# A change to a kernel

A Trainium2 kernel in Tile for eight cores. Each change is traced through the code before it is run; then its result is given, and at the end why.

## The inputs

From the reference program:

~~~python
D_MODEL = 1024
BATCH = 1
SEQ = 2048
DEPTH = 1
HEAD_A = 64
N_HEADS_A = 8
C_A = N_HEADS_A * HEAD_A
R_DECAY = 64
R_ICLR = 64
R_VRES = 32
GN_EPS = HEAD_A * 1e-5
C_B = 512
CONV_W = 3
C_C = 512
POOL_WINDOWS = (2, 4, 8, 16)
N_POOL_GROUPS = 4
G_C = C_C // N_POOL_GROUPS
N_BRANCH = 3
BRANCH_W = 512
NORM_EPS = 1e-6
N_RWKV_IN = 4 * C_A + R_DECAY + R_ICLR
N_CONV_IN = 4 * C_B
N_POOL_IN = 2 * C_C
N_GATE_IN = N_BRANCH * D_MODEL
N_IN = N_RWKV_IN + N_CONV_IN + N_POOL_IN + N_GATE_IN
kernel_name = 'hybrid_rwkv7_shortconv_pool_gated_parallel'
_drawn_inputs = setup_float32
def setup_float32(seed: int = 0) -> dict:
    key = jax.random.key(0)
    ks = iter(jax.random.split(key, 32))
    nrm = lambda shape, scale: scale * jax.random.normal(next(ks), shape, jnp.float32)
    uni = lambda shape, lo, hi: jax.random.uniform(next(ks), shape, jnp.float32, lo, hi)
    L = DEPTH
    Lv = DEPTH - 1
    return {
        'x': nrm((BATCH, SEQ, D_MODEL), 1.0),
        'pre_norm_w': 1.0 + nrm((L, D_MODEL), 0.1),
        'post_norm_w': 1.0 + nrm((L, D_MODEL), 0.1),
        'w_in': nrm((L, D_MODEL, N_IN), D_MODEL ** -0.5),
        'mu_shift': uni((L, N_RWKV_IN), 0.0, 1.0),
        'rwkv_w0': uni((L, C_A), -6.0, -1.0),
        'rwkv_w_up': nrm((L, R_DECAY, C_A), 0.1 * R_DECAY ** -0.5),
        'rwkv_a0': nrm((L, C_A), 0.1),
        'rwkv_a_up': nrm((L, R_ICLR, C_A), R_ICLR ** -0.5),
        'rwkv_k_k': 0.85 + nrm((L, C_A), 0.05),
        'rwkv_k_a': 1.0 + nrm((L, C_A), 0.05),
        'rwkv_r_k': nrm((L, N_HEADS_A, HEAD_A), 0.1),
        'rwkv_gn_w': 1.0 + nrm((L, C_A), 0.1),
        'rwkv_gn_b': nrm((L, C_A), 0.02),
        'vres_down': nrm((Lv, D_MODEL, R_VRES), D_MODEL ** -0.5),
        'vres_mu': uni((Lv, R_VRES), 0.0, 1.0),
        'vres_v0': nrm((Lv, C_A), 0.1),
        'vres_up': nrm((Lv, R_VRES, C_A), R_VRES ** -0.5),
        'conv_w': nrm((L, CONV_W, C_B), CONV_W ** -0.5),
        'pool_w': nrm((L, N_POOL_GROUPS, G_C, G_C), G_C ** -0.5),
        'pool_scale': 1.0 + nrm((L, C_C), 0.1),
        'w_branch': nrm((L, N_BRANCH, BRANCH_W, D_MODEL), BRANCH_W ** -0.5),
        'w_out': nrm((L, D_MODEL, D_MODEL), D_MODEL ** -0.5),
    }
def setup_float32(seed=0):
    import zlib
    import numpy as np
    out = dict(_drawn_inputs(seed))
    spreads = {}
    factors = {'rwkv_w_up': 33.002, 'rwkv_a0': 4.165, 'rwkv_k_k': 8.262, 'rwkv_gn_b': 7.843}
    for name, (base, spread) in spreads.items():
        noise = np.random.default_rng([zlib.crc32(name.encode()), seed]).standard_normal(out[name].shape)
        drawn = base * np.exp(spread * noise) if base else spread * noise
        out[name] = __import__('jax').numpy.asarray(drawn.astype(out[name].dtype))
    for name, factor in factors.items():
        out[name] = (out[name] * factor).astype(out[name].dtype)
    return out
def setup_inputs():
    return {k: jnp.asarray(v).astype(jnp.bfloat16) for k, v in setup_float32(0).items()}
~~~

## The kernel

This version passes the check below. Parts that the changes do not touch are left out, as marked.

~~~python
import numpy as np
import ml_dtypes
import concourse.bass as bass
import concourse.tile as tile
from concourse import mybir
F32 = mybir.dt.float32
BF = mybir.dt.bfloat16
ACT = mybir.ActivationFunctionType
OP = mybir.AluOpType
AX = mybir.AxisListType
NT = 256
HALO = 16
NTH = NT + HALO
D = 1024
KT = 8
L = 128
DEC = float(np.exp(-0.5) / 2.0)
GN_EPS = 64 * 1e-5
LEVELS = (1, 2, 4, 8, 16, 32, 64)
WINS = (2, 4, 8, 16)
C_CONV = 2176
C_POOL = C_CONV + 2048
# ... lines 23 to 25 left out
def _tables():
    bf = ml_dtypes.bfloat16
    ident = np.eye(128, dtype=np.float32)
    i = np.arange(128)
    j = np.arange(128)[:, None]
    incl = (i[None, :] >= j).astype(np.float32)
    strict = (i[None, :] > j).astype(np.float32)
    same = ((i[None, :] // 64) == (j // 64)).astype(np.float32)
    cen = ident - same / 64.0
    ind = np.zeros((128, 2), np.float32)
    ind[:64, 0] = 1
    ind[64:, 1] = 1
# ... lines 38 to 44 stand in the diff
    t = np.arange(16) + 1
    for g, w in enumerate(WINS):
        core[0, 1 + g * 16:1 + (g + 1) * 16] = w / np.minimum(t, w)
    return np.ascontiguousarray(early), np.ascontiguousarray(late), core
def kernel(tc: tile.TileContext, ins: dict, outs: list) -> None:
    nc = tc.nc
    out = outs[0]
# ... lines 52 to 54 left out
    late_d = nc.inline_tensor(late_np, name="ltab")
# ... lines 56 to 61 left out
    with (
        tc.tile_pool(name="const", bufs=1) as cp,
        tc.tile_pool(name="wts", bufs=5) as wp,
        tc.tile_pool(name="main", bufs=1) as mp,
        tc.tile_pool(name="work", bufs=3) as kp,
        tc.tile_pool(name="pm", bufs=3, space=bass.MemoryType.PSUM) as pm,
        tc.tile_pool(name="pr", bufs=5, space=bass.MemoryType.PSUM) as pr,
        tc.manual_schedule(engines={mybir.EngineType.PE}),
    ):
        xt = cp.tile([128, 2, D], BF, name="xt")
        xh = cp.tile([HALO, D], BF, name="xh")
        etab = cp.tile([128, early_np.shape[1]], BF, name="etab_s")
        rows = cp.tile([128, 128], BF, name="rows")
        rows2 = cp.tile([128, 128], BF, name="rows2")
# ... lines 76 to 84 stand in the diff
                src = ins[nm][0]
                if nm in ("rwkv_r_k", "conv_w"):
                    src = src.rearrange("a b -> (a b)")
# ... lines 88 to 108 stand in the diff
        i64 = etab[:, 384:448]
        ind = etab[:, 448:450]
        mask4 = ltab[:, 0:512]
        lvm = [ltab[:, 512 + 128 * i:640 + 128 * i] for i in range(7)]
        wdad_w = cp.tile([128, KT, 128], BF, name="wdad_w")
# ... lines 114 to 121 stand in the diff
            for i in range(2):
                worder.append(f"g{n}{i}")
                wsrc[worder[-1]] = w_in[:, :, C_GATE + n * 1024 + i * 512:C_GATE + n * 1024 + (i + 1) * 512]
        for n in (1, 2, 0):
            worder.append(f"br{n}")
            wsrc[worder[-1]] = w_br[n]
        for i in range(2):
            worder.append(f"o{i}")
# ... lines 130 to 132 left out
        def load_to(n):
            while state["n"] < min(n, len(worder)):
                nm = worder[state["n"]]
                t = wp.tile([128, 4, 1024] if nm.startswith("br") else [128, KT, 512], BF, name="wt", tag="wt")
                if state["n"] < 1:
                    for q in range(4):
                        nc.sync.dma_start(out=t[:, 2 * q:2 * q + 2, :], in_=wsrc[nm][:, 2 * q:2 * q + 2, :])
                else:
                    nc.sync.dma_start(out=t[:], in_=wsrc[nm])
                wt[nm] = t
                state["n"] += 1
# ... lines 144 to 150 stand in the diff
        nc.gpsimd.memset(ones[:], 1.0)
        def rsqrt(dst, src, scale, eps, n, parts=128):
            nc.gpsimd.tensor_scalar(dst, src, scale, eps, OP.mult, OP.add)
            nc.gpsimd.tensor_tensor(dst, dst, neghalf[0:parts, 0:n], OP.pow)
        hT = cp.tile([128, KT, NTH], BF, name="hT")
        ss = cp.tile([128, 3], F32, name="ss")
        rs = cp.tile([128, 3], F32, name="rs")
        dg = cp.tile([128, 2, 128], BF, name="dg")
# ... lines 159 to 167 stand in the diff
            nc.vector.tensor_scalar(dg[:, t, :], ident, rs[:, t:t + 1], None, OP.mult)
        nc.scalar.activation(junk[0:HALO, :], xh[:], ACT.Square, accum_out=ss[0:HALO, 2:3])
        rsqrt(rs[0:HALO, 2:3], ss[0:HALO, 2:3], 1.0 / D, 1e-6, 1, HALO)
        nc.vector.tensor_scalar(dgh[:], ident[0:HALO, 0:HALO], rs[0:HALO, 2:3], ctab[0:HALO, 0:1], OP.mult, OP.mult)
        pcol = lambda nm, i=0: par[:, off[nm] + i:off[nm] + i + 1]
        for t in range(2):
            for kp_ in range(2):
# ... lines 175 to 178 left out
                for k4 in range(4):
                    k = kp_ * 4 + k4
                    dst = hT[:, k, HALO + t * 128:HALO + (t + 1) * 128]
                    if k4 % 2:
                        nc.vector.tensor_scalar(dst, pt[:, k4, :], pcol("pre_norm_w", k), None, OP.mult)
                    else:
                        nc.scalar.activation(dst, pt[:, k4, :], ACT.Copy, scale=pcol("pre_norm_w", k))
            if t == 0:
                pth = pr.tile([128, KT, HALO], F32, name="pth", tag="pr")
                for k in range(KT):
                    nc.tensor.matmul(pth[:, k, :], lhsT=xh[:, k * 128:(k + 1) * 128], rhs=dgh[:], start=True, stop=True)
# ... lines 190 to 196 stand in the diff
        w0h = lambda i: der[:, 17 + i:18 + i]
        a0h = lambda i: der[:, 21 + i:22 + i]
        kkh_s = lambda i: der[:, 25 + i:26 + i]
        ka2 = lambda i: der[:, 29 + i:30 + i]
        ka1 = lambda i: der[:, 33 + i:34 + i]
        def proj(dst, w, c0, lead):
            for k in range(KT):
                nc.tensor.matmul(dst, lhsT=w[:, k, c0:c0 + 128], rhs=hT[:, k, HALO - lead:NTH],
                                 start=(k == 0), stop=(k == KT - 1))
        def pmt_():
            return pm.tile([128, 512], F32, name="ps", tag="pm")
        def shifted(dst, w, c0, mi):
            ps = pmt_()
            proj(ps[:, 0:NT + 1], w, c0, 1)
            tmp = kp.tile([128, NT], F32, name="tmp", tag="tmp")
            nc.scalar.activation(tmp[:], ps[:, 1:NT + 1], ACT.Copy, scale=omm(mi))
            nc.vector.scalar_tensor_tensor(dst, ps[:, 0:NT], pcol("mu_shift", mi), tmp[:], OP.mult, OP.add)
        y_a = mp.tile([128, 4, NT], BF, name="y_a")
        y_b = mp.tile([128, 4, NT], BF, name="y_b")
        y_c = mp.tile([128, 4, NT], BF, name="y_c")
        sza = mp.tile([128, 4, NT], BF, name="sza")
        tg = [mp.tile([128, KT, NT], BF, name=f"tg{n}") for n in range(3)]
# ... lines 219 to 342 stand in the diff
        wa = rp.tile([128, NT], BF, name="wa")
        shifted(wa[:], wdad_w, 0, 16)
        nc.scalar.activation(wa[0:64, :], wa[0:64, :], ACT.Tanh)
        Qc = rp.tile([128, 4, NT], F32, name="Qc", tag="s4a")
        ta = rp.tile([128, 4, NT], BF, name="ta", tag="ta")
        kk = rp.tile([128, 4, NT], BF, name="kk", tag="kk")
        rr = rp.tile([128, 4, NT], BF, name="rr", tag="rr")
        vv = rp.tile([128, 4, NT], BF, name="vv", tag="vv")
        eP = rp.tile([128, 4, 2, L + 1], BF, name="eP")
        em = rp.tile([128, 4, NT], BF, name="em", tag="em")
        nc.gpsimd.memset(eP[:, :, :, 0:1], 1.0)
        shifted(kk[:, 0, :], W("k"), 0, 4)
        for ct in range(4):
            ps = pmt_()
            nc.tensor.matmul(ps[:, 0:NT], lhsT=upad[:, 0, ct * 128:(ct + 1) * 128], rhs=wa[:], start=True, stop=True)
            nc.tensor.matmul(ps[:, NT:2 * NT], lhsT=upad[:, 1, ct * 128:(ct + 1) * 128], rhs=wa[:], start=True, stop=True)
            th = kp.tile([128, NT], F32, name="th", tag="tmp")
            nc.scalar.activation(th[:], ps[:, 0:NT], ACT.Tanh, scale=0.5, bias=w0h(ct))
# ... lines 361 to 439 stand in the diff
        R = [rp.tile([128, 8, 128], BF, name=f"R{c}") for c in range(2)]
        def transposes(src, dst):
            if dst is V:
                for c in range(2):
                    tp = pr.tile([128, 512], F32, name="tpv", tag="pr")
                    for ct in range(4):
                        nc.tensor.matmul(tp[:, ct * 128:(ct + 1) * 128], lhsT=vv[:, ct, c * L:(c + 1) * L], rhs=cen, start=True, stop=True)
                    nc.scalar.copy(V[:, c, :], tp[:])
                return
            tp = pr.tile([128, 2, 512], BF, name="tp", tag="pr")
            for c in range(2):
                for ct in range(4):
                    s_ = src[:, ct, c, 0, :] if dst is None else src[:, ct, c * L:(c + 1) * L]
                    nc.tensor.transpose(tp[:, c, ct * 128:(ct + 1) * 128], s_, ident)
            if dst is None:
                for c in range(2):
                    nc.scalar.copy(R[c][:, :, 0:64], tp[:, c, :].rearrange("p (h d) -> p h d", d=64))
            else:
# ... lines 458 to 479 stand in the diff
                    for u in range(8):
                        nc.tensor.matmul(p1[:, u, :], lhsT=TT[c][:, u, :], rhs=half(X[c][:], s, 0)[:, u], start=True, stop=True)
                    nc.scalar.copy(half(T[c][:], s, 0), v4(p1[:], s))
                p2 = pr.tile([128, 8, 64], F32, name="p2", tag="pr")
# ... lines 484 to 492 stand in the diff
                pb = pr.tile([128, 2, NT], F32, name="pb", tag="pr")
                for j in range(2):
                    nc.tensor.matmul(pb[:, j, :], lhsT=blkr[:, cp2 * 2 + j, :], rhs=rk[:, cp2 * 2 + j, :], start=True, stop=True)
                nc.vector.tensor_tensor(bvv[:, cp2 * 2:cp2 * 2 + 2, :], vv[:, cp2 * 2:cp2 * 2 + 2, :], pb[:], OP.mult)
        WU = [rp.tile([128, 8, 128], BF, name=f"WU{c}", tag=("bt", "kt")[c]) for c in range(2)]
        for c in range(2):
            pa = pr.tile([128, 8, 64], F32, name="pa", tag="pr")
# ... lines 500 to 518 left out
        for c in range(2):
            pn = pr.tile([128, 4, 128], F32, name="pn", tag="pr")
            for h in range(8):
                ct, p0 = h // 2, (h % 2) * 64
                hs = slice(h * 64, (h + 1) * 64)
# ... lines 524 to 531 left out
        for e in range(2):
            p0 = e * 64
            pc = pr.tile([128, 4, 128], F32, name="pc", tag="pr")
            sl = slice(p0, p0 + 64)
# ... lines 536 to 543 left out
            inc = cc.remote_dma_broadcast_einops(Fall[:], Fm[:].rearrange("p a b -> p (a b)"), remote_sem=recv, repeat="R p f -> S p R f")
            cc.wait_inc(recv, inc, acquire=[Fall[:]])
        bonus()
        Qt = rp.tile([128, 2, 4, 128], BF, name="Qt", tag="kh")
        for c in range(2):
            pq = pr.tile([128, 4, 128], F32, name="pq", tag="pr")
            for h in range(8):
# ... lines 551 to 562 stand in the diff
        nc.vector.tensor_copy(Sall[:, 1], Fv[:, 0, :, 64:128])
        for r in range(1, 7):
            for e in range(2):
                sl = slice(e * 64, e * 64 + 64)
                pc = pr.tile([128, 4, 64], F32, name="pc2", tag="pr")
# ... lines 568 to 574 stand in the diff
        nc.gpsimd.memset(Sbd[:], 0.0)
        for e in range(2):
            sl = slice(e * 64, e * 64 + 64)
            nc.vector.tensor_copy(Sbd[sl, 0, :, e, :], Sin[sl])
            pc = pr.tile([128, 4, 64], F32, name="pc3", tag="pr")
            for ct in range(4):
                nc.tensor.matmul(pc[sl, ct, :], lhsT=MT[sl, 0, ct, :], rhs=Sin[sl, ct, :], start=True, stop=True)
# ... lines 582 to 585 left out
        for c in range(2):
            py = pr.tile([128, 512], F32, name="py", tag="pr")
            for h in range(8):
                hs = slice(h * 64, (h + 1) * 64)
# ... lines 590 to 593 left out
                                 start=False, stop=(ct == 3), skip_group_check=True)
            gq = rp.tile([128, 8], F32, name="gq", tag="gq", bufs=2)
            y2 = rp.tile([128, 512], F32, name="y2", tag=("sq", "kkh")[c])
            yn = rp.tile([128, 512], BF, name="yn", tag="yn", bufs=2)
            nc.scalar.activation(y2[:], py[:], ACT.Square)
            nc.vector.tensor_reduce(gq[:], g8(y2[:]), axis=AX.X, op=OP.add)
# ... lines 600 to 618 stand in the diff
            for t in range(2):
                pss = []
                sso = gp.tile([128, 2], F32, name=f"sso{t}")
                for i in range(2):
                    ps = pm.tile([128, 512], F32, name="ps", tag="pm")
                    pss.append(ps)
                    for k in range(KT):
# ... lines 626 to 642 left out
~~~

## The check

Each version is built for the chip and then run in the instruction-level simulator with its race detector on. The run must end, and the outputs must be finite and agree with the reference within bounds. A version can fail by a data race, a semaphore race, a deadlock, NaN or inf, wrong values, a read of memory that it has not written, or a refusal by the build. The simulator fills memory that was never written with NaN and refuses most reads of bytes that still belong to an earlier tile. Tile gives a tile its slot at its first write; tiles of one tag take their slots in the order in which the code first writes them, while other ready work may be reordered; a deadlock over slots is found when the kernel is built. The race detector takes semaphore waits and drains, with what follows from them, as order. Queue order serves between TensorE's matmuls and transposes, except in the row-tile case below; on another engine it does not order a compute instruction's write after an earlier compute instruction's read, whatever the distance. It also counts as data races, when nothing orders them, two engines on one PSUM bank and 32-partition quadrant, reads included; two matmuls from different row tiles of one tiling mode into one bank and quadrant; and two Pool instructions in which different Q7 cores both read or both write the same 16 partitions, the cores being counted from each operand's start partition. A wait on an engine's compute instruction covers its earlier compute instructions. Most reads of SBUF or PSUM bytes last written under another tensor's name are refused, padding included.

## Change 1, to the kernel above

~~~diff
--- before.py
+++ after.py
@@ -38,7 +38,7 @@
     i64 = np.concatenate([np.eye(64), np.eye(64)], axis=0)
     early = np.concatenate([ident, cen, same, i64, ind], axis=1).astype(bf)
     mask4 = np.concatenate([np.ones((128, 128), np.float32), incl, strict, incl], axis=1)
-    lv = [(((i // s) % 2 == 1)[None, :] & ((j // s) == (i // s)[None, :] - 1)).astype(np.float32) for s in LEVELS]
+    lv = [(((j // s) % 2 == 1) & ((i // s)[None, :] == (j // s) - 1)).astype(np.float32) for s in LEVELS]
     late = np.concatenate([mask4] + lv, axis=1).astype(bf)
     core = np.ones((8, 1 + 4 * 16), np.float32)
     core[0, 0] = 0.0
@@ -76,9 +76,9 @@
         ctab = cp.tile([128, 65], F32, name="ctab_s")
         ltab = cp.tile([128, late_np.shape[1]], BF, name="ltab_s")
         upad = cp.tile([128, 2, 512], BF, name="upad")
-        nc.vector.memset(rows[:], 0.0)
-        nc.vector.memset(rows2[:], 0.0)
         nc.vector.memset(upad[:], 0.0)
+        poolw = cp.tile([128, 4, 128], BF, name="poolw")
+        pnw = cp.tile([128, D], BF, name="pnw")
         off = {}
         def load_rows(tile_, base, spec, eng):
             for nm, n in spec:
@@ -88,21 +88,15 @@
                 eng.dma_start(out=tile_[base:base + n, :], in_=src.rearrange("(n p) -> n p", p=128))
                 off[nm] = base
                 base += n
+            return base
         nc.sync.dma_start(out=xt[:, 0, :], in_=x[bass.ds(pid * NT, 128), :])
         nc.sync.dma_start(out=xt[:, 1, :], in_=x[bass.ds(pid * NT + 128, 128), :])
         nc.scalar.dma_start(out=etab[:], in_=early_d[:, :])
-        load_rows(rows, 0, [("pre_norm_w", 8), ("mu_shift", 17)], nc.scalar)
+        n1 = load_rows(rows, 0, [("pre_norm_w", 8), ("mu_shift", 17), ("rwkv_w0", 4), ("rwkv_a0", 4), ("rwkv_k_k", 4), ("rwkv_k_a", 4)], nc.scalar)
         nc.gpsimd.dma_start(out=xh[:], in_=x[bass.ds((pid * NT + (2048 - HALO)) % 2048, HALO), :])
         nc.gpsimd.dma_start(out=ctab[:], in_=core_d[bass.ds(pid, 1), :].to_broadcast([128, 65]))
-        load_rows(rows, 25, [("rwkv_w0", 4), ("rwkv_a0", 4), ("rwkv_k_k", 4), ("rwkv_k_a", 4)], nc.gpsimd)
         nc.gpsimd.dma_start(out=upad[0:64, 0, :], in_=ins["rwkv_w_up"][0])
         nc.gpsimd.dma_start(out=upad[64:128, 1, :], in_=ins["rwkv_a_up"][0])
-        load_rows(rows2, 0, [("rwkv_r_k", 4), ("rwkv_gn_w", 4), ("rwkv_gn_b", 4), ("conv_w", 12), ("pool_scale", 4)], nc.gpsimd)
-        nc.gpsimd.dma_start(out=ltab[:], in_=late_d[:, :])
-        poolw = cp.tile([128, 4, 128], BF, name="poolw")
-        nc.gpsimd.dma_start(out=poolw[:], in_=ins["pool_w"][0].rearrange("g c d -> c g d"))
-        pnw = cp.tile([128, D], BF, name="pnw")
-        nc.gpsimd.dma_start(out=pnw[:], in_=ins["post_norm_w"][0:1, :].to_broadcast([128, D]))
         ident = etab[:, 0:128]
         cen = etab[:, 128:256]
         same = etab[:, 256:384]
@@ -114,8 +108,8 @@
         nc.sync.dma_start(out=wdad_w[:], in_=w_in[:, :, 2048:2176])
         wsrc = {}
         worder = []
-        for nm, c0 in (("k", 512), ("r", 0), ("v", 1024), ("b", C_CONV), ("c", C_CONV + 512), ("u", C_CONV + 1024),
-                       ("cz", C_CONV + 1536), ("z", 1536), ("pu", C_POOL), ("pz", C_POOL + 512)):
+        for nm, c0 in (("k", 512), ("r", 0), ("v", 1024), ("b", C_CONV), ("c", C_CONV + 512), ("z", 1536),
+                       ("u", C_CONV + 1024), ("cz", C_CONV + 1536), ("pu", C_POOL), ("pz", C_POOL + 512)):
             worder.append(nm)
             wsrc[nm] = w_in[:, :, c0:c0 + 512]
         for n in (1, 2, 0):
@@ -144,7 +138,15 @@
         def W(nm):
             load_to(worder.index(nm) + 5)
             return wt[nm]
-        W("k")
+        load_to(2)
+        n2_ = load_rows(rows2, 0, [("rwkv_r_k", 4), ("rwkv_gn_w", 4), ("rwkv_gn_b", 4), ("conv_w", 12), ("pool_scale", 4)], nc.sync)
+        for nm in ("rwkv_r_k", "rwkv_gn_w", "rwkv_gn_b", "conv_w", "pool_scale"):
+            off[nm] += 128
+        load_to(3)
+        nc.sync.dma_start(out=ltab[:], in_=late_d[:, :])
+        load_to(5)
+        nc.sync.dma_start(out=poolw[:], in_=ins["pool_w"][0].rearrange("g c d -> c g d"))
+        nc.sync.dma_start(out=pnw[:], in_=ins["post_norm_w"][0:1, :].to_broadcast([128, D]))
         neghalf = cp.tile([128, 16], F32, name="neghalf")
         nc.gpsimd.memset(neghalf[:], -0.5)
         ones = cp.tile([128, 128], F32, name="ones")
@@ -159,9 +161,9 @@
         dgh = cp.tile([HALO, HALO], BF, name="dgh")
         junk = kp.tile([128, D], BF, name="junk", tag="junk", bufs=1)
         ps = pr.tile([128, 128], BF, name="ps", tag="pr")
-        nc.tensor.transpose(ps[:], rows[:], ident)
+        nc.tensor.transpose(ps[:, 0:n1], rows[0:n1, :], ident[0:n1, 0:n1])
         par = cp.tile([128, 256], F32, name="par")
-        nc.vector.tensor_copy(par[:, 0:128], ps[:])
+        nc.vector.tensor_copy(par[:, 0:n1], ps[:, 0:n1])
         for t in range(2):
             nc.scalar.activation(junk[:], xt[:, t, :], ACT.Square, accum_out=ss[:, t:t + 1])
             rsqrt(rs[:, t:t + 1], ss[:, t:t + 1], 1.0 / D, 1e-6, 1)
@@ -190,7 +192,8 @@
                 nc.vector.tensor_tensor(hT[:, :, 0:HALO], pth[:], par[:, 0:8].unsqueeze(2).to_broadcast([128, KT, HALO]), OP.mult)
         der = cp.tile([128, 40], F32, name="der")
         nc.vector.tensor_scalar(der[:, 0:17], par[:, off["mu_shift"]:off["mu_shift"] + 17], -1.0, 1.0, OP.mult, OP.add)
-        nc.vector.tensor_scalar(der[:, 17:29], par[:, off["rwkv_w0"]:off["rwkv_w0"] + 12], 0.5, None, OP.mult)
+        nc.vector.tensor_scalar(der[:, 17:25], par[:, off["rwkv_w0"]:off["rwkv_w0"] + 8], 0.5, None, OP.mult)
+        nc.vector.tensor_scalar(der[:, 25:29], par[:, off["rwkv_k_k"]:off["rwkv_k_k"] + 4], -1.0, None, OP.mult)
         nc.vector.tensor_scalar(der[:, 29:33], par[:, off["rwkv_k_a"]:off["rwkv_k_a"] + 4], 0.5, None, OP.mult)
         nc.vector.tensor_scalar(der[:, 33:37], par[:, off["rwkv_k_a"]:off["rwkv_k_a"] + 4], -0.5, 1.0, OP.mult, OP.add)
         omm = lambda i: der[:, i:i + 1]
@@ -219,124 +222,128 @@
         mg = mp.tile([128, KT, NT], BF, name="mg")
         bs = mp.tile([128, 4, NT], BF, name="bs")
         cs = mp.tile([128, 4, NT + 2], BF, name="cs")
+        ga = mp.tile([128, 4, NT], BF, name="ga")
         def silu2(dst, src):
             tz_ = kp.tile([128, NT], BF, name="tz_", tag="tzb", bufs=2)
             nc.scalar.activation(tz_[:], src, ACT.Tanh, scale=0.5)
             nc.vector.scalar_tensor_tensor(dst, tz_[:], 1.0, src, OP.add, OP.mult)
+        def gproj(dst, w, c0, lead):
+            for k in range(KT):
+                nc.tensor.matmul(dst, lhsT=w[:, k, c0:c0 + 128], rhs=hT[:, k, HALO - lead:NTH],
+                                 start=(k == 0), stop=(k == KT - 1))
+                if k % 4 == 3:
+                    yield 0.53
         def f_b(j):
-            def f():
-                w = W("b")
-                p = pmt_()
-                for e in range(2):
-                    proj(p[:, e * NT:(e + 1) * NT], w, (2 * j + e) * 128, 0)
-                nc.scalar.copy(bs[:, 2 * j:2 * j + 2, :].rearrange("p a t -> p (a t)"), p[:])
-            return f
+            w = W("b")
+            p = pmt_()
+            for e in range(2):
+                yield from gproj(p[:, e * NT:(e + 1) * NT], w, (2 * j + e) * 128, 0)
+            nc.scalar.copy(bs[:, 2 * j:2 * j + 2, :].rearrange("p a t -> p (a t)"), p[:])
         def f_c(ct):
-            def f():
-                p = pmt_()
-                proj(p[:, 0:NT + 2], W("c"), ct * 128, 2)
-                nc.scalar.copy(cs[:, ct, :], p[:, 0:NT + 2])
-            return f
+            p = pmt_()
+            yield from gproj(p[:, 0:NT + 2], W("c"), ct * 128, 2)
+            nc.scalar.copy(cs[:, ct, :], p[:, 0:NT + 2])
         def f_u(ct):
-            def f():
-                p = pmt_()
-                proj(p[:, 0:NT + 2], W("u"), ct * 128, 2)
-                cu = kp.tile([128, NT + 2], BF, name="cu", tag="cu", bufs=2)
-                nc.vector.tensor_tensor(cu[:], cs[:, ct, :], p[:, 0:NT + 2], OP.mult)
-                yv = kp.tile([128, NT], F32, name="yv", tag="yv", bufs=2)
-                nc.scalar.activation(yv[:], cu[:, 0:NT], ACT.Copy, scale=pcol("conv_w", ct))
-                nc.vector.scalar_tensor_tensor(yv[:], cu[:, 1:NT + 1], pcol("conv_w", 4 + ct), yv[:], OP.mult, OP.add)
-                nc.vector.scalar_tensor_tensor(yv[:], cu[:, 2:NT + 2], pcol("conv_w", 8 + ct), yv[:], OP.mult, OP.add)
-                nc.gpsimd.tensor_tensor(bs[:, ct, :], yv[:], bs[:, ct, :], OP.mult)
-            return f
+            p = pmt_()
+            yield from gproj(p[:, 0:NT + 2], W("u"), ct * 128, 2)
+            cu = kp.tile([128, NT + 2], BF, name="cu", tag="cu", bufs=2)
+            nc.vector.tensor_tensor(cu[:], cs[:, ct, :], p[:, 0:NT + 2], OP.mult)
+            yv = kp.tile([128, NT], F32, name="yv", tag="yv", bufs=2)
+            nc.scalar.activation(yv[:], cu[:, 0:NT], ACT.Copy, scale=pcol("conv_w", ct))
+            nc.vector.scalar_tensor_tensor(yv[:], cu[:, 1:NT + 1], pcol("conv_w", 4 + ct), yv[:], OP.mult, OP.add)
+            nc.vector.scalar_tensor_tensor(yv[:], cu[:, 2:NT + 2], pcol("conv_w", 8 + ct), yv[:], OP.mult, OP.add)
+            nc.gpsimd.tensor_tensor(bs[:, ct, :], yv[:], bs[:, ct, :], OP.mult)
         def f_cz(ct):
-            def f():
-                p = pmt_()
-                proj(p[:, 0:NT], W("cz"), ct * 128, 0)
-                sz = kp.tile([128, NT], BF, name="sz", tag="szb", bufs=2)
-                silu2(sz[:], p[:, 0:NT])
-                nc.gpsimd.tensor_tensor(y_b[:, ct, :], bs[:, ct, :], sz[:], OP.mult)
-            return f
-        zz = {}
+            p = pmt_()
+            yield from gproj(p[:, 0:NT], W("cz"), ct * 128, 0)
+            sz = kp.tile([128, NT], BF, name="sz", tag="szb", bufs=2)
+            silu2(sz[:], p[:, 0:NT])
+            nc.gpsimd.tensor_tensor(y_b[:, ct, :], bs[:, ct, :], sz[:], OP.mult)
         def f_z(ct):
-            def f():
-                z_ = kp.tile([128, NT], BF, name="zz", tag="zzb", bufs=2)
-                shifted(z_[:], W("z"), ct * 128, 12 + ct)
-                tz_ = kp.tile([128, NT], BF, name="tz_", tag="tzb", bufs=2)
-                nc.scalar.activation(tz_[:], z_[:], ACT.Tanh, scale=0.5)
-                nc.vector.scalar_tensor_tensor(sza[:, ct, :], tz_[:], 1.0, z_[:], OP.add, OP.mult)
-            return f
-        pooled = {}
+            z_ = kp.tile([128, NT], BF, name="zz", tag="zzb", bufs=2)
+            ps = pmt_()
+            yield from gproj(ps[:, 0:NT + 1], W("z"), ct * 128, 1)
+            tmp = kp.tile([128, NT], F32, name="tmp", tag="tmp")
+            nc.scalar.activation(tmp[:], ps[:, 1:NT + 1], ACT.Copy, scale=omm(12 + ct))
+            nc.vector.scalar_tensor_tensor(z_[:], ps[:, 0:NT], pcol("mu_shift", 12 + ct), tmp[:], OP.mult, OP.add)
+            tz_ = kp.tile([128, NT], BF, name="tz_", tag="tzb", bufs=2)
+            nc.scalar.activation(tz_[:], z_[:], ACT.Tanh, scale=0.5)
+            nc.vector.scalar_tensor_tensor(sza[:, ct, :], tz_[:], 1.0, z_[:], OP.add, OP.mult)
+            nc.scalar.activation(ga[:, ct, :], sza[:, ct, :], ACT.Copy, scale=pcol("rwkv_gn_w", ct))
         def f_pu(g):
-            def f():
-                p = pmt_()
-                proj(p[:, 0:NTH], W("pu"), g * 128, HALO)
-                us = kp.tile([128, NTH], F32, name="us", tag="us", bufs=2)
-                nc.scalar.copy(us[:], p[:, 0:NTH])
-                cur, w, lo = us, 1, 0
-                while w < WINS[g]:
-                    nx = kp.tile([128, NTH], F32, name="nx", tag="nx", bufs=2)
-                    lo += w
-                    nc.gpsimd.tensor_tensor(nx[:, lo:NTH], cur[:, lo:NTH], cur[:, lo - w:NTH - w], OP.add)
-                    cur, w = nx, w * 2
-                nc.gpsimd.tensor_tensor(cur[:, HALO:2 * HALO], cur[:, HALO:2 * HALO], ctab[:, 1 + g * 16:17 + g * 16], OP.mult)
-                nc.vector.scalar_tensor_tensor(y_c[:, g, :], cur[:, HALO:NTH], 1.0 / WINS[g], us[:, HALO:NTH], OP.mult, OP.subtract)
-            return f
+            p = pmt_()
+            yield from gproj(p[:, 0:NTH], W("pu"), g * 128, HALO)
+            us = kp.tile([128, NTH], F32, name="us", tag="us", bufs=2)
+            nc.scalar.copy(us[:], p[:, 0:NTH])
+            cur, w, lo = us, 1, 0
+            while w < WINS[g]:
+                nx = kp.tile([128, NTH], F32, name="nx", tag="nx", bufs=2)
+                lo += w
+                nc.gpsimd.tensor_tensor(nx[:, lo:NTH], cur[:, lo:NTH], cur[:, lo - w:NTH - w], OP.add)
+                cur, w = nx, w * 2
+            nc.gpsimd.tensor_tensor(cur[:, HALO:2 * HALO], cur[:, HALO:2 * HALO], ctab[:, 1 + g * 16:17 + g * 16], OP.mult)
+            nc.vector.scalar_tensor_tensor(y_c[:, g, :], cur[:, HALO:NTH], 1.0 / WINS[g], us[:, HALO:NTH], OP.mult, OP.subtract)
         def f_pz(g):
-            def f():
-                p = pmt_()
-                proj(p[:, NT:2 * NT], W("pz"), g * 128, 0)
-                nc.tensor.matmul(p[:, 0:NT], lhsT=poolw[:, g, :], rhs=y_c[:, g, :], start=True, stop=True)
-                sz = kp.tile([128, NT], BF, name="sz", tag="szb", bufs=2)
-                silu2(sz[:], p[:, NT:2 * NT])
-                nc.vector.scalar_tensor_tensor(y_c[:, g, :], p[:, 0:NT], pcol("pool_scale", g), sz[:], OP.mult, OP.mult)
-            return f
+            p = pmt_()
+            yield from gproj(p[:, NT:2 * NT], W("pz"), g * 128, 0)
+            nc.tensor.matmul(p[:, 0:NT], lhsT=poolw[:, g, :], rhs=y_c[:, g, :], start=True, stop=True)
+            sz = kp.tile([128, NT], BF, name="sz", tag="szb", bufs=2)
+            silu2(sz[:], p[:, NT:2 * NT])
+            nc.vector.scalar_tensor_tensor(y_c[:, g, :], p[:, 0:NT], pcol("pool_scale", g), sz[:], OP.mult, OP.mult)
         def f_g(n, i, j):
-            def f():
-                w = W(f"g{n}{i}")
-                p = pmt_()
-                proj(p[:, 0:NT], w, j * 256, 0)
-                proj(p[:, NT:2 * NT], w, j * 256 + 128, 0)
-                nc.scalar.activation(tg[n][:, i * 4 + j * 2:i * 4 + j * 2 + 2, :].rearrange("p a t -> p (a t)"), p[:], ACT.Tanh, scale=0.5)
-            return f
+            w = W(f"g{n}{i}")
+            p = pmt_()
+            yield from gproj(p[:, 0:NT], w, j * 256, 0)
+            yield from gproj(p[:, NT:2 * NT], w, j * 256 + 128, 0)
+            nc.scalar.activation(tg[n][:, i * 4 + j * 2:i * 4 + j * 2 + 2, :].rearrange("p a t -> p (a t)"), p[:], ACT.Tanh, scale=0.5)
         def f_br(n, y, dp):
-            def f():
-                wb = W(f"br{n}")
-                p = pmt_()
-                for j in range(2):
-                    dt_ = dp * 2 + j
-                    for k in range(4):
-                        nc.tensor.matmul(p[:, j * NT:(j + 1) * NT], lhsT=wb[:, k, dt_ * 128:(dt_ + 1) * 128], rhs=y[:, k, :],
-                                         start=(k == 0), stop=(k == 3))
-                dst = mg[:, dp * 2:dp * 2 + 2, :].rearrange("p a t -> p (a t)")
-                gsl = tg[n][:, dp * 2:dp * 2 + 2, :].rearrange("p a t -> p (a t)")
-                if n == 1:
-                    nc.vector.scalar_tensor_tensor(dst, gsl, 1.0, p[:], OP.add, OP.mult)
-                else:
-                    gm = kp.tile([128, 512], BF, name="gm", tag="gm", bufs=2)
-                    nc.vector.scalar_tensor_tensor(gm[:], gsl, 1.0, p[:], OP.add, OP.mult)
-                    nc.gpsimd.tensor_tensor(dst, dst, gm[:], OP.add)
-            return f
-        fills = []
-        fills += [(2, f_b(j)) for j in range(2)]
-        fills += [(1, f_c(ct)) for ct in range(4)]
-        fills += [(1, f_u(ct)) for ct in range(4)]
-        fills += [(1, f_cz(ct)) for ct in range(4)]
-        fills += [(1, f_z(ct)) for ct in range(4)]
-        fills += [(1, f_pu(g)) for g in range(4)]
-        fills += [(1, f_pz(g)) for g in range(4)]
-        for n in (1, 2, 0):
-            for i in range(2):
-                for j in range(2):
-                    fills.append((2, f_g(n, i, j)))
-        fills += [(1, f_br(1, y_b, dp)) for dp in range(4)]
-        fills += [(1, f_br(2, y_c, dp)) for dp in range(4)]
+            wb = W(f"br{n}")
+            p = pmt_()
+            for j in range(2):
+                dt_ = dp * 2 + j
+                for k in range(4):
+                    nc.tensor.matmul(p[:, j * NT:(j + 1) * NT], lhsT=wb[:, k, dt_ * 128:(dt_ + 1) * 128], rhs=y[:, k, :],
+                                     start=(k == 0), stop=(k == 3))
+                yield 0.53
+            dst = mg[:, dp * 2:dp * 2 + 2, :].rearrange("p a t -> p (a t)")
+            gsl = tg[n][:, dp * 2:dp * 2 + 2, :].rearrange("p a t -> p (a t)")
+            if n == 1:
+                nc.vector.scalar_tensor_tensor(dst, gsl, 1.0, p[:], OP.add, OP.mult)
+            else:
+                gm = kp.tile([128, 512], BF, name="gm", tag="gm", bufs=2)
+                nc.vector.scalar_tensor_tensor(gm[:], gsl, 1.0, p[:], OP.add, OP.mult)
+                nc.vector.tensor_tensor(dst, dst, gm[:], OP.add)
+        def all_fills():
+            for j in range(2):
+                yield from f_b(j)
+            for ct in range(4):
+                yield from f_c(ct)
+            for ct in range(4):
+                yield from f_z(ct)
+            for ct in range(4):
+                yield from f_u(ct)
+            for ct in range(4):
+                yield from f_cz(ct)
+            for g in range(4):
+                yield from f_pu(g)
+            for g in range(4):
+                yield from f_pz(g)
+            for n in (1, 2, 0):
+                for i in range(2):
+                    for j in range(2):
+                        yield from f_g(n, i, j)
+            for dp in range(4):
+                yield from f_br(1, y_b, dp)
+            for dp in range(4):
+                yield from f_br(2, y_c, dp)
+        fills = all_fills()
         debt = {"v": 0.0}
         def F(n):
             debt["v"] += n
-            while fills and debt["v"] > 0:
-                c_, f = fills.pop(0)
-                f()
+            while debt["v"] > 0.26:
+                c_ = next(fills, None)
+                if c_ is None:
+                    return
                 debt["v"] -= c_
         rp_cm = tc.tile_pool(name="rwkv", bufs=1)
         rp = rp_cm.__enter__()
@@ -361,79 +368,87 @@
             nc.scalar.activation(ta[:, ct, :], ps[:, NT:2 * NT], ACT.Tanh, scale=0.5, bias=a0h(ct))
             for c in range(2):
                 nc.vector.tensor_tensor_scan(Qc[:, ct, c * L:(c + 1) * L], th[:, c * L:(c + 1) * L], ones[:], 0.0, OP.add, OP.add)
-        nc.scalar.activation(eP[:, :, :, 1:L + 1], Qc[:].rearrange("p a (c t) -> p a c t", c=2), ACT.Exp, scale=-DEC)
-        nc.scalar.activation(em[:], Qc[:], ACT.Exp, scale=DEC)
         eL = eP[:, :, :, L:L + 1]
-        for ct in range(1, 4):
-            shifted(kk[:, ct, :], W("k"), ct * 128, 4 + ct)
-        for ct in range(4):
-            shifted(rr[:, ct, :], W("r"), ct * 128, ct)
-        kkh = rp.tile([128, 4, NT], BF, name="kkh", tag="kkh")
+        kkn = rp.tile([128, 4, NT], BF, name="kkn", tag="kkh")
         kmod = rp.tile([128, 4, NT], BF, name="kmod", tag="kmod")
-        for ct in range(4):
-            nc.vector.tensor_scalar(kkh[:, ct, :], kk[:, ct, :], kkh_s(ct), None, OP.mult)
-            nc.vector.tensor_scalar(kmod[:, ct, :], ta[:, ct, :], ka2(ct), ka1(ct), OP.mult, OP.add)
+        tb = rp.tile([128, 4, NT], BF, name="tb")
         sq = rp.tile([128, 4, NT], BF, name="sq", tag="sq")
-        nc.scalar.activation(sq[:], kkh[:], ACT.Square, scale=2.0)
+        rk = rp.tile([128, 4, NT], BF, name="rk")
         AR = rp.tile([128, 4, 2, 2, L], BF, name="AR")
         bt = rp.tile([128, 4, NT], BF, name="bt", tag="bt")
         kt = rp.tile([128, 4, NT], BF, name="kt", tag="kt")
         bh = rp.tile([128, 4, NT], BF, name="bh", tag="bh")
         kh = rp.tile([128, 4, NT], BF, name="kh", tag="kh")
         c2 = lambda a: a.rearrange("p a (c t) -> p a c t", c=2)
-        for ct in range(4):
-            nc.vector.scalar_tensor_tensor(AR[:, ct, :, 0, :], kkh[:, ct, :].rearrange("p (c t) -> p c t", c=2), -2.0,
-                                           eP[:, ct, :, 0:L], OP.mult, OP.mult)
-        nc.vector.scalar_tensor_tensor(bt[:], ta[:], 1.0, kkh[:], OP.add, OP.mult)
-        nc.vector.tensor_tensor(bt[:], bt[:], em[:], OP.mult)
-        nc.vector.tensor_tensor(kmod[:], kmod[:], kk[:], OP.mult)
-        nc.vector.tensor_tensor(kt[:], kmod[:], em[:], OP.mult)
-        for ct in range(4):
-            nc.vector.tensor_tensor(AR[:, ct, :, 1, :], rr[:, ct, :].rearrange("p (c t) -> p c t", c=2), eP[:, ct, :, 1:L + 1], OP.mult)
-        rk = rp.tile([128, 4, NT], BF, name="rk")
+        for hf in range(2):
+            hs = slice(2 * hf, 2 * hf + 2)
+            nc.scalar.activation(em[:, hs], Qc[:, hs], ACT.Exp, scale=DEC)
+            nc.scalar.activation(eP[:, hs, :, 1:L + 1], c2(Qc[:, hs]), ACT.Exp, scale=-DEC)
+            for ct in range(2 * hf, 2 * hf + 2):
+                if ct:
+                    shifted(kk[:, ct, :], W("k"), ct * 128, 4 + ct)
+                nc.vector.tensor_scalar(kkn[:, ct, :], kk[:, ct, :], kkh_s(ct), None, OP.mult)
+                nc.vector.tensor_scalar(kmod[:, ct, :], ta[:, ct, :], ka2(ct), ka1(ct), OP.mult, OP.add)
+            nc.vector.tensor_scalar(tb[:, hs], ta[:, hs], -0.5, -0.5, OP.mult, OP.add)
+            nc.vector.tensor_tensor(bt[:, hs], tb[:, hs], kkn[:, hs], OP.mult)
+            nc.vector.tensor_tensor(bt[:, hs], bt[:, hs], em[:, hs], OP.mult)
+            nc.vector.tensor_tensor(kmod[:, hs], kmod[:, hs], kk[:, hs], OP.mult)
+            nc.vector.tensor_tensor(kt[:, hs], kmod[:, hs], em[:, hs], OP.mult)
+            nc.vector.tensor_tensor(AR[:, hs, :, 0, :], c2(kkn[:, hs]), eP[:, hs, :, 0:L], OP.mult)
+            for ct in range(2 * hf, 2 * hf + 2):
+                shifted(rr[:, ct, :], W("r"), ct * 128, ct)
+            nc.vector.tensor_tensor(AR[:, hs, :, 1, :], c2(rr[:, hs]), eP[:, hs, :, 1:L + 1], OP.mult)
+        nc.scalar.activation(sq[:], kkn[:], ACT.Square)
+        eLf = rp.tile([128, 4, 2], F32, name="eLf")
+        nc.vector.tensor_copy(eLf[:].unsqueeze(3), eL)
+        F(1)
+        SC = [[rp.tile([128, 4, 128], BF, name=f"SC{u}") for u in range(c * 8, c * 8 + 8)] for c in range(2)]
+        T = [rp.tile([128, 8, 128], BF, name=f"T{c}", tag=("kk", "rr")[c]) for c in range(2)]
+        TT = [rp.tile([128, 8, 128], BF, name=f"TT{c}", tag=("ta", "em")[c]) for c in range(2)]
+        def score(c, h):
+            ct, p0 = h // 2, (h % 2) * 64
+            sp = pr.tile([128, 512], F32, name="sp", tag="pr")
+            rhs = AR[p0:p0 + 64, ct, c, :, :]
+            nc.tensor.matmul(sp[:, 0:256], lhsT=bt[p0:p0 + 64, ct, c * L:(c + 1) * L], rhs=rhs, start=True, stop=True)
+            nc.tensor.matmul(sp[:, 256:512], lhsT=kt[p0:p0 + 64, ct, c * L:(c + 1) * L], rhs=rhs, start=True, stop=True)
+            fl = SC[c][h][:].rearrange("p a b -> p (a b)")
+            if h % 2 == 0:
+                nc.vector.tensor_tensor(fl, sp[:], mask4, OP.mult)
+            else:
+                nc.scalar.copy(fl, sp[:])
+                nc.gpsimd.affine_select(fl, fl, [[0, 2], [1, 2], [1, 128]], OP.is_ge, 0.0, base=-1, channel_multiplier=-1)
+        for hf in range(2):
+            for c in range(2):
+                for h in range(4):
+                    score(c, hf * 4 + h)
+                    if h % 2:
+                        F(0.53)
+            if hf == 0:
+                st = pr.tile([128, 512], F32, name="st", tag="pr")
+                for c in range(2):
+                    for ct in range(4):
+                        nc.tensor.matmul(st[:, c * 8 + ct * 2:c * 8 + ct * 2 + 2], lhsT=sq[:, ct, c * L:(c + 1) * L], rhs=ind, start=True, stop=True)
+                n2 = rp.tile([128, 16], F32, name="n2")
+                nc.vector.tensor_scalar(n2[:], st[:, 0:16], 1e-24, None, OP.max)
+                nc.vector.reciprocal(n2[:], n2[:])
+        for c in range(2):
+            for u in range(8):
+                nc.vector.tensor_scalar(T[c][:, u, :], ident, n2[:, c * 8 + u:c * 8 + u + 1], None, OP.mult)
+            nc.scalar.copy(TT[c][:], T[c][:])
         nc.gpsimd.tensor_tensor(rk[:], rr[:], kmod[:], OP.mult)
         for ct in range(4):
             shifted(vv[:, ct, :], W("v"), ct * 128, 8 + ct)
-        st = pr.tile([128, 512], F32, name="st", tag="pr")
-        for c in range(2):
-            for ct in range(4):
-                nc.tensor.matmul(st[:, c * 8 + ct * 2:c * 8 + ct * 2 + 2], lhsT=sq[:, ct, c * L:(c + 1) * L], rhs=ind, start=True, stop=True)
-        n2 = rp.tile([128, 16], F32, name="n2")
-        nc.vector.tensor_scalar(n2[:], st[:, 0:16], 1e-24, None, OP.max)
-        nc.vector.reciprocal(n2[:], n2[:])
-        T = [rp.tile([128, 8, 128], BF, name=f"T{c}", tag=("kk", "rr")[c]) for c in range(2)]
-        TT = [rp.tile([128, 8, 128], BF, name=f"TT{c}", tag=("ta", "em")[c]) for c in range(2)]
         ps = pr.tile([128, 128], BF, name="ps", tag="pr")
-        nc.tensor.transpose(ps[:], rows2[:], ident)
-        nc.vector.tensor_copy(par[:, 128:256], ps[:])
-        for nm in ("rwkv_r_k", "rwkv_gn_w", "rwkv_gn_b", "conv_w", "pool_scale"):
-            off[nm] += 128
+        nc.tensor.transpose(ps[:, 0:n2_], rows2[0:n2_, :], ident[0:n2_, 0:n2_])
+        nc.vector.tensor_copy(par[:, 128:128 + n2_], ps[:, 0:n2_])
         blkr = rp.tile([128, 4, 128], BF, name="blkr")
         for ct in range(4):
-            nc.gpsimd.tensor_scalar(blkr[:, ct, :], same, pcol("rwkv_r_k", ct), None, OP.mult)
-        F(8)
-        SC = [[rp.tile([128, 4, 128], BF, name=f"SC{u}") for u in range(c * 8, c * 8 + 8)] for c in range(2)]
-        for c in range(2):
-            for h in range(8):
-                ct, p0 = h // 2, (h % 2) * 64
-                sp = pr.tile([128, 512], F32, name="sp", tag="pr")
-                rhs = AR[p0:p0 + 64, ct, c, :, :]
-                nc.tensor.matmul(sp[:, 0:256], lhsT=bt[p0:p0 + 64, ct, c * L:(c + 1) * L], rhs=rhs, start=True, stop=True)
-                nc.tensor.matmul(sp[:, 256:512], lhsT=kt[p0:p0 + 64, ct, c * L:(c + 1) * L], rhs=rhs, start=True, stop=True)
-                if h % 2 == 0:
-                    nc.vector.tensor_tensor(SC[c][h][:].rearrange("p a b -> p (a b)"), sp[:], mask4, OP.mult)
-                else:
-                    nc.scalar.copy(SC[c][h][:].rearrange("p a b -> p (a b)"), sp[:])
-                    nc.gpsimd.affine_select(SC[c][h][:].rearrange("p a b -> p (a b)"), SC[c][h][:].rearrange("p a b -> p (a b)"),
-                                            [[0, 2], [1, 2], [1, 128]], OP.is_ge, 0.0, base=-1, channel_multiplier=-1)
-                if h % 2 == 1:
-                    F(0.8)
-        for c in range(2):
-            nc.vector.tensor_tensor(T[c][:], ident.unsqueeze(1).to_broadcast([128, 8, 128]),
-                                    n2[:, c * 8:c * 8 + 8].unsqueeze(2).to_broadcast([128, 8, 128]), OP.mult)
-            nc.scalar.copy(TT[c][:], T[c][:])
-        nc.vector.tensor_tensor(c2(bh[:]), c2(bt[:]), eL.to_broadcast([128, 4, 2, L]), OP.mult)
-        nc.vector.tensor_tensor(c2(kh[:]), c2(kt[:]), eL.to_broadcast([128, 4, 2, L]), OP.mult)
+            nc.vector.tensor_scalar(blkr[:, ct, :], same, pcol("rwkv_r_k", ct), None, OP.mult)
+        for ct in range(4):
+            for c in range(2):
+                sl = slice(c * L, (c + 1) * L)
+                nc.vector.tensor_scalar(bh[:, ct, sl], bt[:, ct, sl], eLf[:, ct, c:c + 1], None, OP.mult)
+                nc.scalar.activation(kh[:, ct, sl], kt[:, ct, sl], ACT.Copy, scale=eLf[:, ct, c:c + 1])
         V = rp.tile([128, 2, 512], BF, name="V")
         bhT = rp.tile([128, 2, 512], BF, name="bhT")
         khT = rp.tile([128, 2, 512], BF, name="khT")
@@ -458,22 +473,21 @@
                 nc.scalar.copy(dst[:], tp[:])
         half = lambda t, s, o: t.rearrange("p u (b e s) -> p u b e s", e=2, s=s)[:, :, :, o, :]
         v4 = lambda t, s: t.rearrange("p u (b s) -> p u b s", s=s)
+        idb = lambda s, o: half(ident.unsqueeze(1), s, o).to_broadcast([128, 8, 64 // s, s])
+        XB = [[rp.tile([128, 8, 128], BF, name=f"X{c}{b}") for b in range(2)] for c in range(2)]
+        for b in range(2):
+            for c in range(2):
+                nc.gpsimd.tensor_copy(XB[c][b][:], ident.unsqueeze(1).to_broadcast([128, 8, 128]))
         for li, s in enumerate(LEVELS):
             nb = 64 // s
-            X, p1, p2 = [None, None], [None, None], [None, None]
+            X = [XB[c][li % 2] for c in range(2)]
             for c in range(2):
-                CM = rp.tile([128, 8, 128], BF, name="CM", tag="CM", bufs=3)
-                for u in range(8):
-                    eng = nc.gpsimd if li >= 4 else nc.vector
-                    eng.tensor_tensor(CM[:, u, :], SC[c][u][:, 0, :], lvm[li], OP.mult)
-                X[c] = rp.tile([128, 8, 128], BF, name="X", tag="X", bufs=3)
-                idb = lambda o: half(ident.unsqueeze(1), s, o).to_broadcast([128, 8, nb, s])
-                nc.gpsimd.tensor_copy(half(X[c][:], s, 1), idb(1))
                 px = pr.tile([128, 8, 64], F32, name="px", tag="pr")
                 for u in range(8):
-                    nc.tensor.matmul(px[:, u, :], lhsT=CM[:, u, :], rhs=half(T[c][:], s, 0)[:, u], start=True, stop=True)
-                nc.vector.tensor_tensor(half(X[c][:], s, 0), v4(px[:], s), idb(0), OP.add)
-                F(0.35)
+                    nc.tensor.matmul(px[:, u, :], lhsT=SC[c][u][:, 0, :], rhs=half(T[c][:], s, 0)[:, u], start=True, stop=True)
+                nc.vector.copy_predicated(half(X[c][:], s, 0),
+                                          half(lvm[li].unsqueeze(1), s, 0).bitcast(mybir.dt.uint16).to_broadcast([128, 8, nb, s]), v4(px[:], s))
+            F(0.53)
             for c in range(2):
                 if s < 64:
                     p1 = pr.tile([128, 8, 64], F32, name="p1", tag="pr")
@@ -484,9 +498,12 @@
                 for u in range(8):
                     nc.tensor.matmul(p2[:, u, :], lhsT=X[c][:, u, :], rhs=half(TT[c][:], s, 1)[:, u], start=True, stop=True)
                 nc.scalar.copy(half(TT[c][:], s, 1), v4(p2[:], s))
-                F(0.35)
+                if li < 5:
+                    nc.gpsimd.tensor_copy(half(X[c][:], s, 0), idb(s, 0))
             if li < 4:
                 transposes(*((AR, None), (bh, bhT), (kh, khT), (vv, V))[li])
+            else:
+                F(0.53)
         bvv = rp.tile([128, 4, NT], BF, name="bvv")
         def bonus():
             for cp2 in range(2):
@@ -551,12 +568,9 @@
                 ct, p0 = h // 2, (h % 2) * 64
                 nc.tensor.matmul(pq[p0:p0 + 64, ct, :], lhsT=WU[c][:, h, 0:64], rhs=SC[c][h][:, 1, :], start=True, stop=True, skip_group_check=True)
             nc.vector.tensor_tensor(Qt[:, c], AR[:, :, c, 1, :], pq[:], OP.add)
-        F(6)
+        F(4.5)
         for ct in range(4):
-            nc.gpsimd.tensor_scalar(bvv[:, ct, :], bvv[:, ct, :], pcol("rwkv_gn_b", ct), None, OP.add)
-        nc.gpsimd.tensor_tensor(bvv[:], bvv[:], sza[:], OP.mult)
-        for ct in range(4):
-            nc.vector.tensor_scalar(sza[:, ct, :], sza[:, ct, :], pcol("rwkv_gn_w", ct), None, OP.mult)
+            nc.vector.scalar_tensor_tensor(bvv[:, ct, :], bvv[:, ct, :], pcol("rwkv_gn_b", ct), sza[:, ct, :], OP.add, OP.mult)
         Fv = Fall[:].rearrange("p r (a b) -> p r a b", b=128)
         Sall = rp.tile([128, 8, 4, 64], BF, name="Sall")
         nc.gpsimd.memset(Sall[:, 0], 0.0)
@@ -568,7 +582,7 @@
                 for ct in range(4):
                     nc.tensor.matmul(pc[sl, ct, :], lhsT=Fv[sl, r, ct, 0:64], rhs=Sall[sl, r, ct, :], start=True, stop=True)
                 nc.vector.tensor_tensor(Sall[sl, r + 1], Fv[sl, r, :, 64:128], pc[sl], OP.add)
-            F(1)
+            F(0.6)
         Sin = rp.tile([128, 4, 64], BF, name="Sin")
         nc.vector.tensor_copy(Sin[:], Sall[:, bass.ds(pid, 1)].squeeze(1))
         Sbd = rp.tile([128, 2, 4, 2, 64], BF, name="Sbd", tag="vv")
@@ -600,19 +614,20 @@
             rsqrt(gq[:], gq[:], 1.0 / 64, GN_EPS, 8)
             nc.vector.tensor_tensor(g8(yn[:]), g8(py[:]), b8(gq[:]), OP.mult)
             yns.append(yn)
-            F(1.5)
+            F(1.1)
         for c in range(2):
             tp = pr.tile([128, 4, 128], BF, name="tpy", tag="pr")
             for ct in range(4):
                 nc.tensor.transpose(tp[:, ct, :], yns[c][:, ct * 128:(ct + 1) * 128], ident)
             yt = kp.tile([128, 4, 128], BF, name="yt", tag="gm", bufs=2)
-            nc.vector.tensor_tensor(yt[:], tp[:], sza[:, :, c * L:(c + 1) * L], OP.mult)
+            nc.vector.tensor_tensor(yt[:], tp[:], ga[:, :, c * L:(c + 1) * L], OP.mult)
             nc.vector.tensor_tensor(y_a[:, :, c * L:(c + 1) * L], yt[:], bvv[:, :, c * L:(c + 1) * L], OP.add)
-            F(1.5)
+            F(1.1)
         rp_cm.__exit__(None, None, None)
         F(1000)
         for dp in range(4):
-            f_br(0, y_a, dp)()
+            for _ in f_br(0, y_a, dp):
+                pass
         with tc.tile_pool(name="gat", bufs=1) as gp:
             wo = [W("o0"), W("o1")]
             ov = out[0].rearrange("(r t p) d -> t p r d", t=2, p=128)
~~~

### Trace

1. The hunks in order.
 - `lv` is transposed (bf16, in `ltab`).
 - The `rows`/`rows2` memsets go, and `poolw`/`pnw` move up.
 - `load_rows` returns its end row, and the loads move to the scalar and sync queues.
 - `worder` moves `z` before `u`.
 - `W("k")` becomes staged `load_to` calls.
 - The rows transpose shrinks to `n1`.
 - `der[:, 25:29]` is scaled by -1 instead of 0.5.
 - The fills become generators, with a new tile `ga`.
 - The rwkv preparation runs in halves (`kkn`, `tb`, `eLf`), and scores precede `v`.
 - The solve uses four `XB` tiles and `copy_predicated`; `CM` goes.
 - `bvv`, `ga` and the F amounts change at the tail.

2. Who writes `rows` now that the memset is gone? The spec gives 8+17+4+4+4+4 = 41 rows, each 128 wide, so `rows[0:41]` is fully written. `rows2` has 4+4+4+12+4 = 28. The transposes read `rows[0:n1, :]` and `rows2[0:n2_, :]` with identities of the same size, so K is 41 and 28. Output 41 is odd. The Trainium skill's PSUM page says that a 2-byte transpose with an odd count zeroes the half-word after the last element. That is column 41 of `ps`, inside its 128 columns, and the copy takes `ps[:, 0:n1]`. Nothing reads it.

3. Are the `par` offsets right? `pre_norm_w` 0, `mu_shift` 8, `w0` 25, `a0` 29, `k_k` 33, `k_a` 37 to 40. `der[:, 17:25]` takes 25..32, 25:29 takes 33..36, 29:37 takes 37..40. All are below 41. The rows2 names start at 128 and end at 155, matching the copy to `par[:, 128:128 + n2_]`.

4. Can a fill read `par[:, 128:156]` before that copy in code order? `f_z` now reads `rwkv_gn_w`, and `f_u` reads `conv_w`. Before the copy come `F(1)` and eight `F(0.53)` (2 halves, 2 chunks, 2 odd heads): 5.24. Each yield costs 0.53 and the loop stops at 0.26 or less, so 10 yields run. `f_b` uses 4 each, 8 in all, and `f_c` 2 each; yield 10 ends `f_c(0)`'s projection. `f_z(0)` begins at yield 17. The copy comes first.

5. Does `f_z(3)` finish before `bvv` reads `sza`? Its last yield is number 24, and its tail runs on request 25. The solve adds seven `F(0.53)` plus three for li 4..6, 5.3, then `F(1)` and `F(4.5)`: total 16.04, about 30 requests. So `sza` and `ga` are written before `scalar_tensor_tensor(bvv...)` and before `yt`. Everything else is drained by `F(1000)` before `f_br(0, ...)`.

6. Weight slots: `wt` has 5, first k, r, v, b, c. `W("r")` in half 0 calls `load_to(6)` and issues z, while half 1 still reads k for ct 2 and 3. Then `f_b` calls `load_to(8)` (u, cz) and `f_c` `load_to(9)` (pu), before `shifted(vv...)` reads v. Does a cycle form? z, u, cz and pu wait for releases of earlier weights, and a release waits for all readers. On the manually ordered PE queue, work before v's last read uses only k, r, b, c and tiles already loaded; the first use of z is at yield 17, after v. The blocked sync DMAs stand behind `ltab`, `poolw` and `pnw`, which were issued earlier. No reader waits on a blocked load.

7. The same question for `T[1]`, tag `rr`: it is written before `tensor_tensor(rk[:], rr[:], kmod[:])` in code. `T[1]`'s first write waits for `rr`'s release, which waits for `rk` on Pool. `rk` needs `rr` and `kmod`, both finished before the scores; it needs no T. Only PE has its order fixed, and its next work is the v projection, which needs no T either. Pool can run `rk`, after which `T[1]` gets its slot. `kk`, `ta` and `em` have their last readers in the half loop, before the T writes.

8. PSUM: a half-done `f_c(1)` holds one of three `pm` slots across the v projections; two rotate. Its remaining matmuls follow in PE order without needing another `pm` tile, so it closes.

9. Algebra of the preparation. Before: `kkh` = 0.5·kk·k_k, AR = -2·kkh·eP, bt = (ta+1)·kkh·em. Now `kkn` = -kk·k_k, AR = kkn·eP, tb = -0.5(ta+1), bt = tb·kkn·em = 0.5(ta+1)·kk·k_k·em. `Square(kkn)` equals the earlier square with scale 2. `eLf` copies column L of `eP` after both halves; `bh` and `kh` are the same products.

10. The solve. `px[i, col]` = sum over j of SC[j, i]·T[j, col], now with no mask on SC. T at level s is block diagonal with blocks of s, so col in even block b draws only from j in block b. The new `lv[j, i]` is true for odd row block j//s and column block one less; the predicate keeps rows in block b+1, exactly the earlier entries. Discarded entries lie off the mask. Could they become inf? SC with `mask4`'s first block of ones was already kept unmasked for even heads; multiplying it by 0 in the earlier `CM` needed it finite too. The exponent bound is DEC·2·128, about 77.6, or e^77.6 near 5e33, and the decay inputs stay well below that; no overflow emerges.

11. X contents: both buffers of each chunk start as identity. li 0, 2, 4, 6 use buffer 0; 1, 3, 5 use buffer 1. After `p1` and `p2`, `half(X, s, 0)` is reset for li < 5: li 0 resets for li 2, li 4 for li 6; li 5 and 6 have no successor. The mask excludes the diagonal, so identity survives in selected columns. For s = 64, nb = 1 and the shapes [128, 8, 1, 64] agree.

12. Operand legality of `copy_predicated`: out SBUF bf16, mask SBUF bf16 seen as uint16 (1.0 is 0x3F80, nonzero), data the only PSUM input. The VectorE page lists its start-partition rule for CopyPredicated; all start at 0. The Trainium skill does not say how it treats fp32 data with a bf16 output. Pool's resets are in SBUF only, start at partition 0, and are ordered by Tile against PE's reads.

13. Space: `CM` and `X` took 6 × 2 KiB; `XB` takes 4 × 2 KiB; `ga` and `tb` add 2 KiB each and `eLf` 32 bytes. Net growth is about 32 bytes.

14. Forecast: no fault follows from the printed lines. The riskiest new accesses are the reads of v and `rr` after later tiles of their tags are written in code; they close because those readers depend on none of the waiting tiles. The predicated copy's dtype handling leaves residual risk of a refusal.

Verdict before the run: it passes the check (chance of passing: 77 in 100).

### Result

The version passed the check.

## Why change 1 passed

A near version read memory that it had not written, or went out of bounds:

~~~text
concourse.bass_interp.WorkerFailure: Worker process crashed during simulation: 1 (exit code 1), 2 (exit code 1), 3 (exit code 1), 4 (exit code 1), 5 (exit code 1), 6 (exit code 1), 7 (exit code 1), 8 (exit code 1)
Worker 1 raised RuntimeError: Attempt to read data for sbuf tensor sza_249 (id: 35) accessed memory that's uninitialized
(The other workers' errors are in this exception's `raised`, and on stderr.)
~~~

From that version to this one:

~~~diff
--- before.py
+++ after.py
@@ -109,6 +109,6 @@
         wsrc = {}
         worder = []
-        for nm, c0 in (("k", 512), ("r", 0), ("v", 1024), ("b", C_CONV), ("c", C_CONV + 512), ("u", C_CONV + 1024),
-                       ("cz", C_CONV + 1536), ("z", 1536), ("pu", C_POOL), ("pz", C_POOL + 512)):
+        for nm, c0 in (("k", 512), ("r", 0), ("v", 1024), ("b", C_CONV), ("c", C_CONV + 512), ("z", 1536),
+                       ("u", C_CONV + 1024), ("cz", C_CONV + 1536), ("pu", C_POOL), ("pz", C_POOL + 512)):
             worder.append(nm)
             wsrc[nm] = w_in[:, :, c0:c0 + 512]
@@ -320,9 +320,9 @@
                 yield from f_c(ct)
             for ct in range(4):
+                yield from f_z(ct)
+            for ct in range(4):
                 yield from f_u(ct)
             for ct in range(4):
                 yield from f_cz(ct)
-            for ct in range(4):
-                yield from f_z(ct)
             for g in range(4):
                 yield from f_pu(g)
~~~

The change could most easily have broken at the `bvv` line, `nc.vector.scalar_tensor_tensor(bvv[:, ct, :], ..., sza[:, ct, :], OP.add, OP.mult)`. It reads all four slices of `sza`, which only the fill `f_z` writes. Fills are emitted by `F`, each yield charged 0.53, so code order decides whether `f_z` has run by then.

In the printed calls, `F(1)` takes 2 yields, the eight `F(0.53)` in the scores 8, the ten in the solve 10, and `F(4.5)` 8: 28 requests. In this version `f_b` takes yields 1 to 8, `f_c` 9 to 16 and `f_z` 17 to 24. The tail of `f_z(3)` runs on request 25, so `sza` and `ga` are written first. The line that keeps it right is `yield from f_z(ct)` ahead of `f_u`, with `z` ahead of `u` in `worder`.

In the near version `f_u` takes 17 to 24, `f_cz` 25 to 32 and `f_z` starts at 33. Request 28 falls in `f_cz(1)`, and even request 30 in `f_cz(2)`, so no slice of `sza` is written. Its message names `sza_249` as uninitialized. The reader is likely the `bvv` line, since the message does not name the instruction. That this unwritten memory may not be read comes from the message; the order comes from the code.

On a chip. No chip run of this version is shown, and a pass in the simulator leaves that open.

The trace in hindsight. The forecast was right. Step 5 decided it: its 30 requests and request 25 recount correctly, 28 from the printed calls and 2 from an `F(1)` in the left-out lines. Step 14 named other accesses as riskiest.

Step 8 is false: "half-done `f_c(1)`" holds a `pm` slot and "Its remaining matmuls follow". After 10 yields `f_c(0)` is the one suspended, all 8 of its matmuls are issued, and only its `nc.scalar.copy` remains; `f_c(1)` has not started. Two slots still rotate for the v projections.

The pass settles, for build and simulator, the doubts on `copy_predicated` dtypes in step 12, the weight slots in step 6 and the `rr` tag in step 7.

To carry over. When background work is emitted in budgeted slices and a later line reads its result, count the slices granted before that line and check that the producer's last slice, tail included, falls within them.
